# A change to a kernel

A Trainium2 kernel in Tile. Each change is traced through the code before it is run; then its result is given, and at the end why.

## The inputs

From the reference program:

~~~python
D_MODEL = 1024
BATCH = 1
SEQ = 1024
DEPTH = 1
SSM_D_INNER = D_MODEL
SSM_HEAD_DIM = 64
SSM_HEADS = SSM_D_INNER // SSM_HEAD_DIM
SSM_GROUPS = 4
SSM_D_STATE = 128
SSM_CONV = 4
SSM_CHUNK = 128
SSM_CONV_DIM = SSM_D_INNER + 2 * SSM_GROUPS * SSM_D_STATE
SB_HEAD_DIM = 128
SB_HEADS = 4
SB_QBLK = 128
NSA_HEAD_DIM = 64
NSA_Q_HEADS = 8
NSA_KV_HEADS = 2
CMP_STRIDE = 16
CMP_LEN = 2 * CMP_STRIDE
SEL_BLOCK = 64
N_SEL = 8
WINDOW = 512
NSA_QBLK = 32
D_FF = 11 * D_MODEL // 4
FFN_CONV = 3
NORM_EPS = 1e-6
NEG = -1e30
BIG = 1e30
IN_SPLIT_SIZES = (SSM_D_INNER, SSM_CONV_DIM, SSM_HEADS, 3 * SB_HEADS * SB_HEAD_DIM,
                  NSA_Q_HEADS * NSA_HEAD_DIM, 6 * NSA_KV_HEADS * NSA_HEAD_DIM, 3 * NSA_Q_HEADS, 3 * D_MODEL)
D_IN = sum(IN_SPLIT_SIZES)
kernel_name = "hybrid_ssd_stickbreak_nsa_block"
~~~

The reference program's inputs, by name, type and shape:

~~~text
x: float32 [1, 1024, 1024]
pre_mix_norm: float32 [1, 1024]
w_in: float32 [1, 1024, 9000]
ssm_conv_w: float32 [1, 4, 2048]
ssm_conv_b: float32 [1, 2048]
ssm_dt_bias: float32 [1, 16]
ssm_a_log: float32 [1, 16]
ssm_d: float32 [1, 16]
ssm_norm: float32 [1, 1024]
cmp_pos_k: float32 [1, 32, 64]
cmp_w1_k: float32 [1, 2048, 64]
cmp_w2_k: float32 [1, 64, 64]
cmp_pos_v: float32 [1, 32, 64]
cmp_w1_v: float32 [1, 2048, 64]
cmp_w2_v: float32 [1, 64, 64]
w_br_ssm: float32 [1, 1024, 1024]
w_br_sb: float32 [1, 512, 1024]
w_br_nsa: float32 [1, 512, 1024]
w_out: float32 [1, 1024, 1024]
post_mix_norm: float32 [1, 1024]
pre_ffn_norm: float32 [1, 1024]
ffn_w_up: float32 [1, 1024, 5632]
ffn_conv_w: float32 [1, 3, 5632]
ffn_conv_b: float32 [1, 5632]
ffn_w_down: float32 [1, 2816, 1024]
post_ffn_norm: float32 [1, 1024]
~~~

## The kernel

This version passes the check below. Parts that the changes do not touch are left out, as marked.

~~~python
import itertools
from contextlib import ExitStack, nullcontext
import numpy as np
import concourse.bass as bass
import concourse.tile as tile
from concourse import mybir
from concourse._compat import with_exitstack
F32 = mybir.dt.float32
R32 = mybir.dt.float32r
BF = mybir.dt.bfloat16
AF = mybir.ActivationFunctionType
OP = mybir.AluOpType
AX = mybir.AxisListType.X
PSUM = bass.MemoryType.PSUM
DRAM = bass.MemoryType.DRAM
# ... lines 16 to 22 left out
PV_PRE, PV_FFN, PV_SSM, PV_D, PV_CW, PV_CB, PV_FW, PV_FB, PV_PM, PV_PF = np.cumsum(
    [0, 8, 8, 8, 8, 64, 16, 132, 44, 8]).tolist()
PV_N = PV_PF + 8
C_TI, C_MD, C_ME, C_TS, C_NT, C_SM = [128 * i for i in range(6)]
C_N = 7 * 128
SWAP = 32, 127
def consts():
# ... lines 30 to 33 left out
    key[list(SWAP)] = SWAP[::-1]
# ... lines 35 to 63 left out
    bias = b.reshape(2, 4, 8, 128, 64).transpose(0, 2, 3, 1, 4).reshape(16, 128, 256)
# ... lines 65 to 69 left out
    add = np.where(valid, np.where(forced, f(1e30), f(0)), f(NEG)).astype(f)
    fa = np.stack([fac, add], 1).reshape(8, 128, 32).transpose(1, 0, 2).reshape(128, 256)
    some = (p >= 31).astype(f)[:, None]
    return dict(c_tab=tab, c_aug=aug, c_qa=qa.reshape(128, 192), c_bias=np.ascontiguousarray(bias),
                c_fa=np.ascontiguousarray(fa), c_some=some)
def layout(a):
# ... lines 76 to 85 left out
    x = g.pop("x")[0]
# ... lines 87 to 135 left out
DOWN = [(0, 2), (2, 4)]
LAST = [(0, 512), (512, 768), (768, 1024)]
START_GATES = 1
N_GATES = 12
SB_GATES = (12, 14, 16, 18, 22, 24)
SB_LATE = 24
NSA_FILL = (2, 0)
NSA_SLOTS = 9
NSA_LAG = 3
NSA_EARLY = 32
NSA_LEAD = 0
NSA_SWITCH = (10, 1)
# ... lines 148 to 156 stand in the diff
U0_BUFS = 6
U1_BUFS = 2
SNAPS = 6
OSQ = 6
ORDER7 = (1, 2, 6, 7, 5, 4, 3)
N_FIRST = 4
SB_SLO = 1
SB_WLO = 0
O_POOL = (0, 2)
# ... lines 166 to 169 left out
def trunk(ctx: ExitStack, tc: tile.TileContext, A: dict, outT: bass.AP, dbg=None):
    nc = tc.nc
    act = nc.scalar.activation
    V, P = nc.vector, nc.gpsimd
    in_order = [False]
    def pe(f):
        def g(*a, **k):
            i = f(*a, **k)
            return tc.keep_in_program_order(i) if in_order[0] else i
        return g
    mm, tr = pe(nc.tensor.matmul), pe(nc.tensor.transpose)
    def fl(ap):
        return ap.bitcast(F32)
    cp = ctx.enter_context(tc.tile_pool(name="const", reuse_waits="tile", bufs=1))
    dram = ctx.enter_context(tc.tile_pool(name="scratch", reuse_waits="tile", bufs=1, space=DRAM))
    wp = ctx.enter_context(tc.tile_pool(name="w", reuse_waits="tile", bufs=1))
# ... lines 186 to 188 left out
    tp = mixers.enter_context(tc.tile_pool(name="tables", side="right", reuse_waits="tile", bufs=1))
# ... lines 190 to 195 left out
    ident = cp.tile([128, 128], F32, name="ident")
    tri_i = tab[:, C_TI:C_TI + 128]
# ... lines 198 to 200 left out
    def rsqrt_mean(r, v, ps, n):
        act(r, ps, AF.Ln, scale=1.0 / n, bias=eps)
        V.tensor_scalar(v, ps, 1.0 / n, EPS, op0=OP.mult, op1=OP.add)
        act(r, r, AF.Exp, scale=-0.5)
        V.tensor_tensor(v, v, r, op=OP.mult)
        V.scalar_tensor_tensor(v, v, -0.5, r, op0=OP.mult, op1=OP.mult)
        return V.scalar_tensor_tensor(r, v, 1.5, r, op0=OP.add, op1=OP.mult)
    def sigmoid(dst, src):
        act(dst, src, AF.Exp, scale=-1.0)
        act(dst, dst, AF.Ln, bias=1.0)
        act(dst, dst, AF.Exp, scale=-1.0)
    def pvc(base, i, n=1):
        return pv[:, base + i:base + i + n]
    scr = {}
    def scratch(name, shape):
        scr[name] = dram.tile(shape, F32, name=name, tag=name)
        return scr[name]
    y_d = scratch("y_d", [16 * 128, T])
    g_d = scratch("g_d", [24 * 128, T])
    x1_d = scratch("x1_d", [DM, T])
    if dbg is not None:
        dbg.update(scr)
    def load_w(src, n, tiles=None, raw=None):
# ... lines 224 to 229 left out
        for c in range(0, n, w):
            s = slice(c, c + w)
            (V if tiles else P).tensor_tensor(lo[:, s], raw[:, s], fl(hi[:, s]), op=OP.subtract)
        return hi, lo
    def fm_unit(pool, w, rhs, nk, halves=(0, 1)):
        hi, lo = w
        out = []
        for h in halves:
            ps = pool.tile([128, 512], F32, name="dense", tag="dense")
            for k in range(nk):
                s = slice(k * 128, (k + 1) * 128)
                for a, b in ((hi, 0), (hi, 1), (lo, 0)):
                    mm(ps, a[:, s], rhs(k, h)[b], start=k == 0 and a is hi and b == 0, stop=k == nk - 1 and a is lo)
            out.append(ps)
        return out
    def half_unit(pool, w, rhs, nk, h, out):
        ps = pool.tile([128, 512], F32, name="dense", tag="dense")
        out.append(ps)
        hi, lo = w
        for k in range(nk):
            s = slice(k * 128, (k + 1) * 128)
            for a, b in ((hi, 0), (hi, 1), (lo, 0)):
                mm(ps, a[:, s], rhs(k, h)[b], start=k == 0 and a is hi and b == 0, stop=k == nk - 1 and a is lo)
            yield
    def hs(h):
        return slice(h * 512, (h + 1) * 512)
    def conv(o, h, ps, taps, bias, halo):
        n = len(taps) - 1
        act(o, ps, AF.Identity, bias=bias, scale=taps[0])
# ... lines 259 to 264 left out
    st1 = ctx.enter_context(ExitStack())
    hx = ExitStack()
    hp = hx.enter_context(tc.tile_pool(name="hT", reuse_waits="tile", bufs=1))
    h_hi = hp.tile([128, 8, T], R32, name="h_hi")
    h_lo = hp.tile([128, 8, T], R32, name="h_lo")
    psd = st1.enter_context(tc.tile_pool(name="psd", reuse_waits="tile", bufs=2, space=PSUM))
    psa = st1.enter_context(tc.tile_pool(name="psa", reuse_waits="tile", bufs=1, space=PSUM))
    def h_rhs(k, h):
        s = slice(h * 512, (h + 1) * 512)
# ... lines 274 to 281 left out
    def ps_o():
        return ps_("o")
    def ps_b(dt=F32):
# ... lines 285 to 288 left out
    xp = early.enter_context(tc.tile_pool(name="xt", side="right", reuse_waits="tile", bufs=1))
# ... lines 290 to 292 left out
    tmw = start.enter_context(tc.tile_pool(name="tm_w", side="right", reuse_waits="tile", bufs=1))
    n1 = ExitStack()
    n1p = n1.enter_context(tc.tile_pool(name="n1", side="right", reuse_waits="tile", bufs=1))
# ... lines 296 to 350 left out
    def ps_d():
        return psd.tile([128, 512], F32, name="dense", tag="dense")
    def norm(h, ss):
        ps = ps_d()
        for n in range(4):
            mm(ps[:, n:n + 1], ss[:, n * 128:(n + 1) * 128], ones[:, 0:1], start=True, stop=True)
        rt, rq = [n1p.tile([128, 4], F32, name=f"r{n}", bufs=2) for n in "tq"]
        factor.append(rsqrt_mean(rt, ps[:, 4:8], ps[:, 0:4], DM))
        V.tensor_scalar(rq, rt, 0.125, None, op0=OP.mult)
        rb = n1p.tile([128, 4, 128], F32, name="rb")
        act(rb, rt[:, :, None].to_broadcast([128, 4, 128]), AF.Copy)
        r = ps_b()
        for n in range(4):
            tr(r[:, n * 128:(n + 1) * 128], rb[:, n, :], ident)
        return rq, r
# ... lines 366 to 378 left out
        for n, ps in enumerate(itertools.chain(*pss)):
# ... lines 380 to 391 left out
    def unit_steps(u, evict):
        w = load_w(A["wfm"][u], 1024)
        for h in range(2):
            ps, = fm_unit(psd, w, h_rhs, 8, halves=(h,))
            evict(h, ps)
            yield
    def fine_steps(u, evict):
        w = load_w(A["wfm"][u], 1024)
        for h in range(2):
            out = []
            yield from half_unit(psd, w, h_rhs, 8, h, out)
            evict(h, out[0])
    class Fill:
        def __init__(self, *gens):
            self.g = itertools.chain(*gens)
        def take(self, n):
            for _ in itertools.islice(self.g, n):
                pass
# ... lines 410 to 413 left out
    def weights7(wx, src0, src1, n):
        raws = []
        for m, src in enumerate((src0, src1)):
# ... lines 417 to 419 left out
            raws.append(raw)
        a11, a12, a21, a22 = [r[:, s] for r in raws for s in (slice(0, n), slice(n, 2 * n))]
# ... lines 422 to 424 left out
        P.tensor_tensor(wlo, raws[0], fl(whi), op=OP.subtract)
# ... lines 426 to 428 left out
        u3, u1, u2, u4 = [x[:, s] for x in (f31, f24) for s in (slice(0, n), slice(n, 2 * n))]
        P.tensor_tensor(u1, a21, a22, op=OP.add)
        P.tensor_tensor(u2, u1, a11, op=OP.add)
        P.tensor_tensor(u4, u2, a12, op=OP.add)
        act(h24, f24, AF.Copy)
        P.tensor_tensor(l24, f24, fl(h24), op=OP.subtract)
        P.tensor_tensor(u3, a11, a21, op=OP.add)
        act(h31, f31, AF.Copy)
        P.tensor_tensor(l31, f31, fl(h31), op=OP.subtract)
        act(ahi, a22, AF.Copy)
        P.tensor_tensor(alo, a22, fl(ahi), op=OP.subtract)
        lo, up = slice(0, n), slice(n, 2 * n)
        return {1: (whi[:, lo], wlo[:, lo]), 2: (whi[:, up], wlo[:, up]), 3: (h24[:, up], l24[:, up]),
                4: (ahi, alo), 5: (h31[:, up], l31[:, up]), 6: (h24[:, lo], l24[:, lo]), 7: (h31[:, lo], l31[:, lo])}
    def product(ps, w, rhs, q, first):
        hi, lo = w[q]
        for k, b in enumerate(rhs[q]):
            s = slice(k * 128, (k + 1) * 128)
            for n, (x, y) in enumerate(((hi, b[0]), (hi, b[1]), (lo, b[0]))):
                mm(ps, x[:, s], y, start=first and k == 0 and n == 0, stop=k == len(rhs[q]) - 1 and n == 2,
                   skip_group_check=True)
# ... lines 450 to 454 left out
    gp = hx.enter_context(tc.tile_pool(name="gp", reuse_waits="tile", bufs=2))
    def gates(j0, j1, steps=unit_steps):
        for j in range(j0, j1):
            def evict(h, ps):
                e = gp.tile([128, 512], F32, name="gate_e")
                sigmoid(e, ps)
                nc.sync.dma_start(g_d[j * 128:(j + 1) * 128, hs(h)], e)
            yield from steps(U_GATE + j, evict)
    s_d = scratch("s_d", [24 * 128, T])
    def ssm_units():
        wx = early.enter_context(tc.tile_pool(name="wx0", side="right", reuse_waits="tile", bufs=2))
        ev = early.enter_context(tc.tile_pool(name="ev", side="right", reuse_waits="tile", bufs=2))
# ... lines 467 to 485 left out
        for q, m in itertools.product(range(4), (0, 2, 1)):
            u0 = 6 * q + 2 * m
            halos = [ev.tile([128, 4], F32, name="halo", bufs=4) for _ in range(2)]
            def evict(n, h, ps):
                o = ev.tile([128, 512], F32, name="o")
                if m < 2:
                    cu = q * 4 + 2 * m + n
                    conv(o, h, ps, [pvc(PV_CW, 4 * cu + 3 - d) for d in range(4)], pvc(PV_CB, cu), halos[n])
                act(o, o if m < 2 else ps, AF.Silu)
                nc.sync.dma_start(s_d[(u0 + n) * 128:(u0 + n + 1) * 128, hs(h)], o)
            w = weights7(wx, A["wfm"][U_SSM + u0], A["wfm"][U_SSM + u0 + 1], 512)
            x, y, z, v = ps_d(), ps_s(), ps_t(), (ps_o, ps_b)[m % 2]()
# ... lines 498 to 510 left out
            evict(1, 0, v)
            V.tensor_tensor(z, z, s3, op=OP.subtract)
            evict(1, 1, z)
            product(x, w, rhs, 3, False)
            evict(0, 1, x)
    ssm_units()
    tc.keep_in_program_order(nc.scalar.preload_act_table_set(TABLE))
    early.close()
    both = ExitStack()
    keep = both.enter_context(tc.tile_pool(name="keep", side="right", reuse_waits="tile", bufs=1))
    dte = keep.tile([128, 2, 8, 16], F32, name="dte")
    dta = keep.tile([128, 8, 16], F32, name="dta")
# ... lines 523 to 529 stand in the diff
    V.tensor_copy(mask_d, tab[:, C_MD:C_MD + 128])
    nsa = ExitStack()
    nsa_stage(nc, tc, nsa, locals())
    nsa.close()
    hd = both.enter_context(tc.tile_pool(name="sb_ssd", side="right", reuse_waits="tile", bufs=2))
    def row_t(dt=F32):
        return hd.tile([128, 512], dt, name="row", bufs=26)
    def ssm_rows(q, ns, row=row_t):
        for n in ns:
            r = []
            for h in range(2):
                r.append(row())
                nc.sync.dma_start(r[h], s_d[(6 * q + n) * 128:(6 * q + n + 1) * 128, hs(h)])
            ssm[q].append(r)
# ... lines 544 to 549 left out
    lop = st2.enter_context(tc.tile_pool(name="lo", reuse_waits="tile", bufs=1))
    third = both.enter_context(tc.tile_pool(name="third", side="right", reuse_waits="tile", bufs=2))
# ... lines 552 to 564 left out
def nsa_stage(nc, tc, es, env):
    E = L(env)
    A, act, V, P, mm, tr, fl = E.A, E.act, E.V, E.P, E.mm, E.tr, E.fl
    ident, ps_s, ps_t, ps_o, ps_b, ps_tb = E.ident, E.ps_s, E.ps_t, E.ps_o, E.ps_b, E.ps_tb
    kp = es.enter_context(tc.tile_pool(name="nsa_k", reuse_waits="tile", bufs=1))
# ... lines 570 to 584 left out
    mask_e = kp.tile([128, 128], BF, name="mask_e")
    V.tensor_copy(mask_e, E.tab[:, C_ME:C_ME + 128])
    start = ExitStack()
    tmw = start.enter_context(tc.tile_pool(name="tm_w2", side="right", reuse_waits="tile", bufs=1))
    early = ExitStack()
    wk = early.enter_context(tc.tile_pool(name="nsa_w", side="right", reuse_waits="tile", bufs=1))
    ks_ = ExitStack()
    kt = ks_.enter_context(tc.tile_pool(name="nsa_kt", side="right", reuse_waits="tile", bufs=1))
# ... lines 593 to 603 left out
    ck = ck_.enter_context(tc.tile_pool(name="cmp", reuse_waits="tile", bufs=1))
    pos = ck.tile([128, 2, 2, 8, 2], F32, name="pos")
    nc.sync.dma_start(pos.rearrange("p s b l q -> p (s b l q)"), A["pos"])
    half = [slice(0, 64), slice(64, 128)]
    for s in range(2):
# ... lines 609 to 614 left out
        def evict(h, ps):
            for b, g, q in itertools.product(range(2), range(2), range(2)):
                V.tensor_tensor(kk[b][half[q], :, g * 64 + h * 32:g * 64 + (h + 1) * 32],
                                ps[half[g]].rearrange("p (c l q) -> p q l c", l=8, q=2)[:, q],
                                pos[half[g], s, b, :, q, None].to_broadcast([64, 8, 32]), op=OP.add)
        for _ in E.unit_steps(E.U_CMP + s, evict):
            pass
        ph = ps_o()
# ... lines 623 to 625 left out
        e = ck.tile([128, 64], F32, name="ce", bufs=2)
        E.sigmoid(e[:127], ph[:127, :64])
        V.tensor_tensor(e[:127], ph[:127, :64], e[:127], op=OP.mult)
        pt = ps_b()
        tr(pt[:64, :127], e[:127], ident[:127, :127])
        ht = ck.tile([64, 2, 2, 64], F32, name="ht", bufs=2)
        V.memset(ht, 0.0)
        for d in range(2):
            V.tensor_copy(ht[:, :, d, 1:64], pt[:64, :128].rearrange("p (g n) -> p g n", g=2)[:, :, :63])
        pk = ps_b()
# ... lines 636 to 641 left out
        for g in range(2):
            dst = (KC if s == 0 else VC)[g]
            P.memset(dst, 0.0)
# ... lines 645 to 647 left out
    kg = es.enter_context(tc.tile_pool(name="nsa_kg", reuse_waits="tile", bufs=1))
# ... lines 649 to 651 left out
    kx = kx_.enter_context(tc.tile_pool(name="nsa_kx", reuse_waits="tile", bufs=1))
# ... lines 653 to 683 left out
    fill = E.Fill(E.gates(START_GATES, N_GATES, E.fine_steps))
# ... lines 685 to 692 left out
    act(da, da, AF.Exp, scale=-1.0)
    act(da, da, AF.Ln, bias=1.0)
# ... lines 695 to 701 left out
    wk = es.enter_context(tc.tile_pool(name="nsa_q", reuse_waits="tile", bufs=2))
# ... lines 703 to 705 left out
    def compressed(g, i):
# ... lines 707 to 717 left out
        ps = pq[:, 256:]
        for a in range(2):
            mm(ps[:, a * 128:(a + 1) * 128], qT[:, a, :], KC[g], start=True, stop=True)
        bias = wk.tile([128, 256], F32, name="cbias")
# ... lines 722 to 724 left out
        V.tensor_tensor(ps, ps, bias, op=OP.add)
# ... lines 726 to 754 left out
        pt = ps_b()
# ... lines 756 to 760 left out
        po = pt[:, 256:]
# ... lines 762 to 782 left out
    def maxima(g, i):
# ... lines 784 to 787 left out
        for h in range(4):
            for a in range(2):
# ... lines 790 to 792 left out
                for n, (c0, c1) in enumerate(parts):
# ... lines 794 to 796 left out
                    last = c1 == hi
# ... lines 798 to 804 left out
                    yield
        pz = ps_t()
        p3 = pz[:, :256].bitcast(BF)
        m = pz[:, 256:264].rearrange("p (h a) -> p h a", a=2)
        V.tensor_reduce(m, mx, axis=AX, op=OP.max)
# ... lines 810 to 813 left out
        for _ in range(MM_LAG):
            yield
        for h in range(4):
            tr(p3[96:128, h * 128:(h + 1) * 128], MM[:, h, :], ident_b)
        V.tensor_copy(Q1[96:128, :], p3[96:128])
    def attend():
        run = []
        def score(g, i, a, kb):
            Q1, Q2, _ = res[g, i]
            pz = ps_s()
            ks = slice(kb * 128, (kb + 1) * 128)
# ... lines 825 to 827 left out
            act(w.rearrange("p h q -> p (h q)"), pz, AF.Exp)
            if kb == i:
                P.affine_select(w, w, pattern=[[0, 4], [1, 128]], compare_op=OP.is_ge, fill=0.0, base=0,
                                channel_multiplier=-1)
            elif a == 1 and kb == i - 4:
                P.affine_select(w, w, pattern=[[0, 4], [-1, 128]], compare_op=OP.is_ge, fill=0.0, base=-1,
# ... lines 834 to 838 left out
            P.tensor_tensor(lo, wf, fl(hi), op=OP.subtract)
            return hi, lo
        def value(w, g, i, a, kb):
            k0 = max(0, i - 4) if a else 0
            if kb == k0:
                po[0] = ps_o()
            hi, lo = w
            mm(po[0][:65], V_hi[:, kb, a, g], hi, start=kb == k0, stop=False)
            mm(po[0][:65], V_lo[:, kb, a, g], hi, start=False, stop=False)
            mm(po[0][:65], V_hi[:, kb, a, g], lo, start=False, stop=kb == i)
            if kb == i:
                oT = wk.tile([128, 512], F32, name="oT", bufs=2)
                act(oT[:65], po[0][:65], AF.Copy)
                later.append((1, lambda: merge(oT, g, i, a)))
        def merge(oT, g, i, a):
            y = res[g, i][2]
            pb = ps_s()
            pbv = pb[:, :4 * 66].rearrange("p (h d) -> p h d", h=4)
            for h in range(4):
                tr(pbv[:, h, 0:65], oT[:65, h * 128:(h + 1) * 128], ident[:65, :65])
# ... lines 859 to 861 left out
            V.tensor_tensor(pbv[:, :, 0:64], pbv[:, :, 0:64], f[:, :, None].to_broadcast([128, 4, 64]), op=OP.mult)
            V.tensor_tensor(y, y, pbv[:, :, 0:64], op=OP.add)
            if a == 1:
                later.append((2, lambda: finish(g, i, y)))
        def finish(g, i, y):
            pt = ps_s()
            yf = y.rearrange("p h d -> p (h d)")
            for a in range(2):
                tr(pt[:, a * 128:(a + 1) * 128], yf[:, a * 128:(a + 1) * 128], ident)
            yT = wk.tile([128, 2, 128], F32, name="yT", bufs=1)
            act(yT.rearrange("p a b -> p (a b)"), pt[:, :256], AF.Copy)
            r0 = (12 + 2 * g) * 128
            nc.sync.dma_start(E.y_d[r0:r0 + 256, i * 128:(i + 1) * 128].rearrange("(a p) q -> p a q", p=128), yT)
        po, later, wait = [None], [], []
        while True:
            b = yield
            now = [f for n, f in later if n == 0]
            later[:] = [(n - 1, f) for n, f in later if n > 0]
            wait.append(b and (score(*b), *b))
            for f in now:
                f()
            b = yield
            if len(wait) > NSA_LAG:
                b = wait.pop(0)
# ... lines 886 to 889 left out
    E.in_order[0] = True
    att = attend()
    next(att)
    for n in range(-2, 17):
# ... lines 894 to 904 left out
        blocks = [None] * lead + [next(it) if (m + 1) * nb // cnt > m * nb // cnt else None for m in range(cnt)]
# ... lines 906 to 908 left out
        for m, b in enumerate(blocks):
# ... lines 910 to 914 left out
            idle = next(ga, 0) == 0
            ready = n != 7 or m >= NSA_SWITCH[0]
            if ready:
                idle = next(gb, 0) == 0 and idle
            fill.take(NSA_FILL[0] if b is None else NSA_FILL[1] + idle)
            next(att)
            if ready:
                next(gb, 0)
        for _ in itertools.chain(ga, gb):
            pass
    df = E.dta.rearrange("p c h -> p (c h)")
    ps = ps_b()
    for n, lhs in enumerate((E.tri_i, E.ones, E.tab[:, C_TS:C_TS + 128])):
        mm(ps[:, n * 128:(n + 1) * 128], lhs, df, start=True, stop=True)
    fc = "p c h -> p (c h)"
    act(E.acu.rearrange(fc), ps[:, :128], AF.Copy)
    act(E.eac.rearrange(fc), ps[:, :128], AF.Exp)
    act(E.eend.rearrange(fc), ps[:, 128:256], AF.Exp)
    te = E.dte[:, 1].rearrange(fc)
    act(te, ps[:, 256:384], AF.Exp)
    V.tensor_tensor(te, te, E.dte[:, 0].rearrange(fc), op=OP.mult)
# ... lines 936 to 942 stand in the diff
    E = L(env)
# ... lines 944 to 950 stand in the diff
        def ev_q(c, ps):
            act(q_hi[c], ps, AF.Copy, scale=SB_SCALE)
            V.scalar_tensor_tensor(q_lo[c], ps, SB_SCALE, fl(q_hi[c]), op0=OP.mult, op1=OP.subtract)
        def ev_k(c, ps):
            act(k_hi[c], ps, AF.Copy)
            V.tensor_tensor(k_lo[c], ps, fl(k_hi[c]), op=OP.subtract)
            hi, lo, src = [x.rearrange("p (t k) -> p t k", k=128) for x in (k_hi[c], k_lo[c], ps)]
            for m, n in (SWAP, SWAP[::-1]):
                act(hi[:, :, m], src[:, :, n], AF.Copy)
                V.tensor_tensor(lo[:, :, m], src[:, :, n], fl(hi[:, :, m]), op=OP.subtract)
        def ev_v(c, ps):
# ... lines 962 to 965 left out
                act(vs[:, :, m], src[:, :, n], AF.Copy)
            pt = E.psd.tile([128, 512], F32, name="dense", tag="dense")
            for j in range(4):
                s = slice(j * 128, (j + 1) * 128)
                tr(pt[:, s], vT[:, s], ident)
            act(v_hi[c], pt, AF.Copy)
            V.tensor_tensor(v_lo[c], pt, fl(v_hi[c]), op=OP.subtract)
        for n, ev in enumerate((ev_q, ev_k, ev_v)):
# ... lines 974 to 980 stand in the diff
        def cols(kb):
            j = kb - 4 * c
            return j, min(max(j, 0) * 128, 256), slice(kb % 4 * 128, (kb % 4 + 1) * 128)
        def strict(x, kb):
            j, c0, _ = cols(kb)
            if j >= 0:
                dg = slice(c0, (j + 1) * 128)
                V.tensor_tensor(x[:, dg], x[:, dg], E.sb_mask[:, 256 - (dg.stop - c0):], op=OP.min)
        def score(kb):
# ... lines 990 to 997 left out
            act(a[:, c0:], a[:, c0:], AF.Exp)
            act(a[:, c0:], a[:, c0:], AF.Ln, bias=1.0)
# ... lines 1000 to 1003 left out
            st[kb] = pz, a, z
        def carry(kb):
            _, c0, _ = cols(kb)
            pz, a, _ = st[kb]
            if kb < top:
                b0 = cols(kb + 1)[1]
                row = a[SWAP[0]:SWAP[0] + 1, b0:]
                V.tensor_tensor(row, row, st[kb + 1][0][0:1, b0:], op=OP.subtract)
            s_hi = tl("s_hi", R32)
            s_lo = tl("s_lo", R32)
            act(s_hi[:, c0:], a[:, c0:], AF.Copy)
            (P if SB_SLO else V).tensor_tensor(s_lo[:, c0:], a[:, c0:], fl(s_hi[:, c0:]), op=OP.subtract)
            mm(pz[:, c0:], E.neg_tri_r, s_hi[:, c0:], start=True, stop=False)
            mm(pz[:, c0:], E.neg_tri_r, s_lo[:, c0:], start=False, stop=True)
        def value(kb):
            _, c0, ks = cols(kb)
            pz, _, z = st[kb]
            V.tensor_tensor(z[:, c0:], z[:, c0:], pz[:, c0:], op=OP.add)
            act(z[:, c0:], z[:, c0:], AF.Exp)
            strict(z, kb)
            w_hi = tl("w_hi", R32)
            w_lo = tl("w_lo", R32)
            act(w_hi[:, c0:], z[:, c0:], AF.Copy)
            (P if SB_WLO else V).tensor_tensor(w_lo[:, c0:], z[:, c0:], fl(w_hi[:, c0:]), op=OP.subtract)
            for n, (l, r) in enumerate(((v_hi, w_hi), (v_lo, w_hi), (v_hi, w_lo))):
                last[0] = mm(po[:, c0:], l[kb // 4][:, ks], r[:, c0:], start=kb == top and n == 0, stop=kb == 0 and n == 2,
                   skip_group_check=True)
        for n in range(top + 3):
            for f, m in ((carry, n - 1), (value, n - 2), (score, n)):
# ... lines 1033 to 1039 stand in the diff
        gens = [chain(h, 1, ps_s, ps_o, *qkv), chain(h, 0, ps_t, ps_b, *qkv)]
        n = m = i = 0
        while gens:
            for x in list(gens):
                if len(gens) == 2 and x is gens[1] and n % 2:
                    continue
                if next(x, 0) == 0:
                    gens.remove(x)
                m += SB_FILL[h]
                fill.take(int(m))
                m -= int(m)
                i += 1
                if late and i > SB_LATE:
                    with tc.issue_after(last[0].ins):
                        late.take(2)
            n += 1
    last = [None]
    st = [[] for _ in range(4)]
    E.Fill(project(0, st[0])).rest()
    cut = SB_GATES
    for h in range(4):
        more = [project(h + 1, st[h + 1])] if h < 3 else []
        if h == 3:
            E.ssm_rows(0, range(6))
        fill = E.Fill(*more, E.gates(cut[h], cut[h + 1], E.fine_steps))
        late = E.Fill(E.gates(cut[4], cut[5], E.fine_steps)) if h == 3 else None
        attend(h, fill, late, *st[h])
        fill.rest()
    with tc.issue_after(last[0].ins):
        late.rest()
def ssd_stage(nc, tc, es, env):
    E = L(env)
    A, act, V, P, mm, tr, fl = E.A, E.act, E.V, E.P, E.mm, E.tr, E.fl
# ... lines 1073 to 1143 stand in the diff
            r = wk.tile([128, 4], F32, name="r")
# ... lines 1145 to 1172 stand in the diff
            hi, lo = [yb.tile([128, T], R32, name=f"y{n}{k}") for n in ("hi", "lo")]
            nc.sync.dma_start(fl(lo), E.y_d[(k0 + k) * 128:(k0 + k + 1) * 128, :])
            act(hi, fl(lo), AF.Copy)
            V.tensor_tensor(lo, fl(lo), fl(hi), op=OP.subtract)
            out.append([(hi[:, E.hs(h)], lo[:, E.hs(h)]) for h in range(2)])
        return out
    class Bank:
        def tile(self, *a, **k):
            return ps_s()
    def branch(br, k0, src, ys):
        ys = ys or rows(k0)
        ahead = [E.load_w(A[src][0], 512)]
        for j in range(8):
            w = ahead.pop()
            if j < 7:
                ahead.append(E.load_w(A[src][j + 1], 512))
            for h in range(2):
                e = E.row_t()
                nc.sync.dma_start(e, E.g_d[(br * 8 + j) * 128:(br * 8 + j + 1) * 128, E.hs(h)])
                out = []
                yield from E.half_unit(Bank(), w, lambda k, h: ys[k][h], 4, h, out)
                if br == 2:
                    d = E.part[h, j] = E.lo_t(F32)
                    V.tensor_tensor(d, out[0], e, op=OP.mult)
                else:
                    V.tensor_tensor(e, out[0], e, op=OP.mult)
                    P.tensor_tensor(E.part[h, j], E.part[h, j], e, op=OP.add)
    held = E.ssm
    gens = [None] * 4
    E.ssm_rows(1, range(4), E.third_t)
# ... lines 1203 to 1222 stand in the diff
    A, act, V, P, mm, tr, fl, pvc = E.A, E.act, E.V, E.P, E.mm, E.tr, E.fl, E.pvc
    load_w, fm_unit = E.load_w, E.fm_unit
    mp = es.enter_context(tc.tile_pool(name="hi", reuse_waits="tile", bufs=1))
    def hi_t(dt=R32):
        return mp.tile([128, 512], dt, name="hi", bufs=16)
    lo_t = E.lo_t
    mix, h2 = {}, {}
    hs = E.hs
    br = ExitStack()
    bt = br.enter_context(tc.tile_pool(name="br", reuse_waits="tile", bufs=2))
    E.st1.close()
    psd = es.enter_context(tc.tile_pool(name="psd2", reuse_waits="tile", bufs=6, space=PSUM))
    psn = es.enter_context(tc.tile_pool(name="psn", reuse_waits="tile", bufs=2, space=PSUM))
    for j0 in range(0, 8, 2):
        two = []
        for j in (j0, j0 + 1):
# ... lines 1239 to 1241 left out
            two.append((j, w, e))
        for h in range(2):
            for j, w, e in two:
                ps, = fm_unit(psd, w, lambda k, h: E.ys[k, h], 8, halves=(h,))
                b = e[:, hs(h)]
                V.tensor_tensor(b, ps, b, op=OP.mult)
                P.tensor_tensor(b, E.part[h, j], b, op=OP.add)
# ... lines 1249 to 1254 left out
    up_ = es.enter_context(tc.tile_pool(name="up", side="right", reuse_waits="tile", bufs=U_BUFS))
    op2 = es.enter_context(tc.tile_pool(name="o", reuse_waits="tile", bufs=1))
# ... lines 1257 to 1259 left out
    ow = op.enter_context(tc.tile_pool(name="ow", reuse_waits="tile", bufs=2))
    rows, w_o = [], {}
    for h in range(2):
        o = [x_t(F32) for _ in range(8)]
        rows.append(o)
        def sumsq(sums, src, eng=V):
            sq = ow.tile([128, 512], F32, name="osq", bufs=OSQ)
            act(sq, src, AF.Square)
            if sums[0] is None:
                sums[0] = sq
            else:
                eng.tensor_tensor(sums[0], sums[0], sq, op=OP.add)
        def sum_up(sqs, n):
            mm(sums[0], E.ones, sqs[n], start=n == 0, stop=n == 7, skip_group_check=True)
        def rstd(*sums):
            ps = psn.tile([128, 512], F32, name="psn", tag="psn")
            for n, (ss,) in enumerate(sums):
                mm(ps, E.ones, ss, start=n == 0, stop=n == len(sums) - 1)
            return factor(ps, ss)
        def factor(ps, ss):
            V.tensor_scalar(ss, ps, 1.0 / DM, EPS, op0=OP.mult, op1=OP.add)
            act(ps, ps, AF.Ln, scale=1.0 / DM, bias=E.eps)
            act(ps, ps, AF.Exp, scale=-0.5)
# ... lines 1283 to 1294 left out
        ss, st = [None], [None]
        sums, sqs = [], []
        if h == 1:
            sums.append(psn.tile([128, 512], F32, name="psn", tag="psn"))
        for j in range(8):
            x = ow.tile([128, 512], F32, name="ox", bufs=8)
            nc.sync.dma_start(x, A["xT"][j * 128:(j + 1) * 128, hs(h)])
            V.scalar_tensor_tensor(o[j], o[j], pvc(PV_PM, j), r, op0=OP.mult, op1=OP.mult)
            e = P if j in O_POOL else V
            e.tensor_tensor(o[j], o[j], x, op=OP.add)
            if h == 0:
                sumsq(st if j in O_POOL else ss, o[j], e)
            else:
                sq = ow.tile([128, 512], F32, name="osq", bufs=OSQ)
                act(sq, o[j], AF.Square)
                sqs.append(sq)
                sum_up(sqs, j)
            nc.sync.dma_start(E.x1_d[j * 128:(j + 1) * 128, hs(h)], o[j])
        r = rstd(ss, st) if h == 0 else factor(sums[0], ow.tile([128, 512], F32, name="osq", bufs=OSQ))
        for j in range(9):
            if j < 8:
                i = V.scalar_tensor_tensor(o[j], o[j], pvc(PV_FFN, j), r, op0=OP.mult, op1=OP.mult)
# ... lines 1317 to 1319 left out
            if j > 0:
                hi, lo = h2[h, j - 1]
                if j - 1 in H_POOL:
                    P.tensor_tensor(lo, o[j - 1], fl(hi), op=OP.subtract)
# ... lines 1324 to 1327 left out
    wx = wx_.enter_context(tc.tile_pool(name="wx", reuse_waits="tile", bufs=2))
    fw = es.enter_context(tc.tile_pool(name="ffn", side="right", reuse_waits="tile", bufs=1))
    def bank():
# ... lines 1331 to 1335 left out
    m_d = E.scratch("m_d", [NFF * 128, T])
    m7_d = E.scratch("m7_d", [4 * len(DOWN7) // 2 * 7 * 128, 512])
    def conv(u, h, ps, st):
        s = u % 2
        if h == 0:
            st["halo", s] = halos[:, 4 * (u % 16):4 * (u % 16) + 4]
        st[s, h] = up_.tile([128, 512], F32, name=f"u{s}", bufs=(U0_BUFS, U1_BUFS)[s])
        E.conv(st[s, h], h, ps, [pvc(PV_FW, 3 * u + 2 - d) for d in range(3)], pvc(PV_FB, u), st["halo", s])
        if s == 0:
            act(ps, st[0, h], AF.Gelu_apprx_tanh)
# ... lines 1346 to 1369 left out
    later = []
    def combine(p, b11, b12, b21, b22):
# ... lines 1372 to 1377 left out
        def two():
# ... lines 1379 to 1394 left out
    def up_pair(f, rhs, between=None):
        st = {}
# ... lines 1397 to 1402 left out
        V.tensor_tensor(y, y, s1, op=OP.add)
# ... lines 1404 to 1410 left out
        V.tensor_tensor(s2, z, s2, op=OP.subtract)
# ... lines 1412 to 1414 left out
        V.tensor_tensor(v, v, s2, op=OP.add)
        conv(2 * f + 1, 0, v, st)
        V.tensor_tensor(z, z, s3, op=OP.subtract)
# ... lines 1418 to 1457 left out
        V.tensor_tensor(lo, whole, fl(hi), op=OP.subtract)
# ... lines 1459 to 1473 left out
    def down7(c, sets, w0=None):
        def product2(ps, q, n, first):
            hi, lo = w[q]
            for k in range(2):
                s = slice((2 * n + k) * 128, (2 * n + k + 1) * 128)
                b = sets[k][q]
                for m, (x, y) in enumerate(((hi, b[0]), (hi, b[1]), (lo, b[0]))):
                    mm(ps, x[:, s], y, start=first and k == 0 and m == 0, stop=k == 1 and m == 2,
                       skip_group_check=True)
# ... lines 1483 to 1526 left out
    last = len(DOWN) - 1
    f0, nf = DOWN[last]
    ms = [[None, None] for _ in range(nf)]
    ws = []
    def w_split(j, place):
        ws.append(load_w(A[f"wdn{last}"][j], 512, place, up_.tile([128, 512], F32, name="snap", bufs=SNAPS)))
    for k in range(nf):
        ms[k][0] = m_split(f0 + k, 0)
# ... lines 1535 to 1537 left out
        ms[k][1] = m_split(f0 + k, 1)
# ... lines 1539 to 1541 left out
    x1p = es.enter_context(tc.tile_pool(name="x1", reuse_waits="tile", bufs=1))
# ... lines 1543 to 1547 left out
    def norm_rows(ss, W):
        n = W // 128
        ps, r = [psn.tile([128, 512], F32, name="psn", tag="psn") for _ in range(2)]
# ... lines 1551 to 1554 left out
        rb = up_.tile([128, 512], F32, name="u1", bufs=U1_BUFS)
# ... lines 1556 to 1560 left out
        ps = ps[:, :W]
        v = up_.tile([128, 512], F32, name="u1", bufs=U1_BUFS)[:, :W]
        act(v, ps, AF.Identity, scale=1.0 / DM, bias=E.eps)
        act(ps, ps, AF.Ln, scale=1.0 / DM, bias=E.eps)
        act(ps, ps, AF.Exp, scale=-0.5)
        V.tensor_tensor(v, v, ps, op=OP.mult)
        V.scalar_tensor_tensor(v, v, -0.5, ps, op0=OP.mult, op1=OP.mult)
        V.scalar_tensor_tensor(ps, v, 1.5, ps, op0=OP.add, op1=OP.mult)
        return ps
    def start_norm(h, s, ss, norm):
        W = s.stop - s.start
# ... lines 1572 to 1578 left out
    for s0, s1 in LAST:
        h = s0 // 512
        s = slice(s0 - h * 512, s1 - h * 512)
        W = s1 - s0
# ... lines 1583 to 1617 left out
def kernel(**inputs):
# ... lines 1619 to 1623 left out
    A = {k: nc.dram_tensor("in_" + k, v.shape, mybir.dt.from_np(v.dtype), kind="ExternalInput").ap()
# ... lines 1625 to 1630 left out
~~~

## The check

Each version is built for the chip and then run in the instruction-level simulator with its race detector on. The run must end, and the outputs must be finite and agree with the reference within bounds. A version can fail by a data race, a semaphore race, a deadlock, NaN or inf, wrong values, a read of memory that it has not written, or a refusal by the build. The simulator fills memory that was never written with NaN and refuses most reads of bytes that still belong to an earlier tile. Tile gives a tile its slot at its first write; tiles of one tag take their slots in the order in which the code first writes them, while other ready work may be reordered; a deadlock over slots is found when the kernel is built.

## Change 1, to the kernel above

~~~diff
--- before.py
+++ after.py
@@ -148,9 +148,9 @@
 MM_LAG = 3
 SB_FILL = (2.2, 2.2, 2.2, 2)
 SSD_AT = (0, 1, 8, 9)
-SSD_LEAD = 2
-SSD_FILL = 3
-DEC_BUFS = 4
+SSD_FROM = 2
+SSD_FILL = 2, 1, 1
+SSD_LATE = 0, 0
 X_BUFS = 36
 W_BUFS = (3, 4, 4)
 U_BUFS = 4
@@ -523,7 +523,10 @@
     acu = keep.tile([128, 8, 16], F32, name="acu")
     eac = keep.tile([128, 8, 16], F32, name="eac")
     eend = keep.tile([128, 8, 16], F32, name="eend")
-    ac_d = scratch("ac_d", [8, 16, 128])
+    ac_d = dram.tile([3, 8, 16, 128], BF, name="ac_d", tag="ac_d")
+    sel = keep.tile([24, 8], BF, name="sel")
+    V.tensor_tensor(sel, ident[0:24, 0:8], ident[0:24, 8:16], op=OP.add)
+    V.tensor_tensor(sel, sel, ident[0:24, 16:24], op=OP.add)
     ident_b = keep.tile([128, 128], BF, name="ident_b")
     V.tensor_copy(ident_b, ident)
     mask_d = keep.tile([128, 128], BF, name="mask_d")
@@ -936,7 +939,12 @@
     tr(ps[:, 384:512], E.acu.rearrange(fc), ident)
     ac = wk.tile([128, 128], F32, name="ac", bufs=1)
     act(ac, ps[:, 384:512], AF.Copy, scale=-1.0)
-    nc.sync.dma_start(E.ac_d.rearrange("c h t -> (c h) t"), ac)
+    for n in range(3):
+        b = wk.tile([128, 128], BF, name="ab", bufs=3)
+        act(b, ac, AF.Copy)
+        nc.sync.dma_start(E.ac_d[n].rearrange("c h t -> (c h) t"), b)
+        if n < 2:
+            V.tensor_tensor(ac, ac, b, op=OP.subtract)
     E.in_order[0] = False
     fill.rest()
 def sb_stage(nc, tc, es, env):
@@ -944,7 +952,7 @@
     A, act, V, P, mm, tr, fl = E.A, E.act, E.V, E.P, E.mm, E.tr, E.fl
     ident, ps_s, ps_t, ps_o, ps_b = E.ident, E.ps_s, E.ps_t, E.ps_o, E.ps_b
     row_t = E.row_t
-    wk = es.enter_context(tc.tile_pool(name="sb_w", reuse_waits="tile", bufs=2))
+    wks = [es.enter_context(tc.tile_pool(name=f"sb_w{c}", reuse_waits="tile", bufs=2)) for c in range(2)]
     def project(h, res):
         res.extend([row_t(R32) for _ in range(2)] for _ in range(6))
         q_hi, q_lo, k_hi, k_lo, v_hi, v_lo = res
@@ -974,7 +982,7 @@
             yield from E.fine_steps(E.U_SB + 3 * h + n, ev)
     def chain(h, c, ps_z, ps_out, q_hi, q_lo, k_hi, k_lo, v_hi, v_lo):
         def tl(nm, dt=F32, bufs=None):
-            return wk.tile([128, 512], dt, name=nm, tag=f"{nm}{c}", bufs=bufs)
+            return wks[c].tile([128, 512], dt, name=nm, bufs=bufs)
         po = ps_out()
         top = 4 * c + 3
         st = {}
@@ -1033,7 +1041,7 @@
                 if 0 <= m <= top:
                     f(top - m)
                     yield
-        y = wk.tile([128, 512], F32, name="ysb", bufs=2)
+        y = wks[1].tile([128, 512], F32, name="ysb", bufs=2)
         act(y, po, AF.Copy)
         nc.sync.dma_start(E.y_d[(8 + h) * 128:(9 + h) * 128, c * 512:(c + 1) * 512], y)
     def attend(h, fill, late, *qkv):
@@ -1073,71 +1081,71 @@
     ident, ps_s, ps_t, ps_o, ps_b, pvc = E.ident, E.ps_s, E.ps_t, E.ps_o, E.ps_b, E.pvc
     wk = es.enter_context(tc.tile_pool(name="ssd_w", reuse_waits="tile", bufs=2))
     yb = es.enter_context(tc.tile_pool(name="ssd_y", reuse_waits="tile", bufs=1))
-    marks = []
     def scan(q, x0, x1, B, C):
         xs = x0, x1
         state = wk.tile([128, 4, 64], F32, name="state")
-        bank_b, bank_o = (E.ps_d, E.ps_d) if q % 2 else (ps_b, ps_o)
         sf = state.rearrange("p h d -> p (h d)")
         hs = slice(4 * q, 4 * q + 4)
-        def decay(c):
-            d = wk.tile([128, 4, 128], F32, name="dec", bufs=DEC_BUFS)
-            nc.sync.dma_start(d, E.ac_d[c:c + 1, hs, :].to_broadcast([128, 4, 128]))
-            return d
+        ac = wk.tile([24, 512], BF, name="ac")
+        nc.sync.dma_start(ac, E.ac_d[:, :, hs, :].rearrange("a c h t -> (a c) (h t)"))
         def front(c):
             h, cs = c // 4, slice(c % 4 * 128, (c % 4 + 1) * 128)
-            dec = ahead.pop(0)
+            pseg = E.ps_d()
+            mm(pseg, E.sel[:, c:c + 1].to_broadcast([24, 128]), ac, start=True, stop=True)
+            dec = wk.tile([128, 4, 128], F32, name="dec", bufs=3)
+            for n in range(4):
+                act(dec[:, n], pseg[:, n * 128:(n + 1) * 128], AF.Relu,
+                    bias=E.acu[:, c, 4 * q + n:4 * q + n + 1])
+            df = dec.rearrange("p h t -> p (h t)")
+            act(df, df, AF.Exp, scale=-1.0)
+            ce = None
+            if c > 0:
+                ce = wk.tile([128, 4, 128], F32, name="ce", bufs=3)
+                act(ce.rearrange("p h t -> p (h t)"), pseg, AF.Exp, scale=-1.0)
+                P.tensor_tensor(ce, ce, C[h][:, None, cs].to_broadcast([128, 4, 128]), op=OP.mult)
             pt = ps_t()
             for n in range(2):
                 tr(pt[:, n * 128:(n + 1) * 128], xs[n][h][:, cs], ident)
             tr(pt[:, 256:384], B[h][:, cs], ident)
             mm(pt[:, 384:512], B[h][:, cs], C[h][:, cs], start=True, stop=True)
-            for n in range(4):
-                act(dec[:, n], dec[:, n], AF.Relu, bias=E.acu[:, c, 4 * q + n:4 * q + n + 1])
-            df = dec.rearrange("p h t -> p (h t)")
-            act(df, df, AF.Exp, scale=-1.0)
-            xd = wk.tile([128, 2, 4, 64], F32, name="xd", bufs=4)
+            Bc = wk.tile([128, 2, 128], F32, name="Bc", bufs=3)
+            V.tensor_tensor(Bc[:, 1], pt[:, 384:512], E.tri_i, op=OP.mult)
+            act(Bc[:, 0], pt[:, 256:384], AF.Copy)
+            xd = wk.tile([128, 2, 4, 64], F32, name="xd", bufs=3)
             V.tensor_tensor(xd, pt[:, None, :256].rearrange("p a (h d) -> p a h d", h=4).to_broadcast([128, 2, 4, 64]),
                             E.dte[:, :, c, hs, None].to_broadcast([128, 2, 4, 64]), op=OP.mult)
-            Bc = wk.tile([128, 2, 128], F32, name="Bc", bufs=4)
-            V.tensor_tensor(Bc[:, 1], pt[:, 384:512], E.tri_i, op=OP.mult)
-            act(Bc[:, 0], pt[:, 256:384], AF.Copy)
-            P.tensor_tensor(dec, dec, Bc[:, 1:2, :].to_broadcast([128, 4, 128]), op=OP.mult)
-            return c, h, cs, xd, dec, Bc
-        def back(c, h, cs, xd, W, Bc):
-            pb = bank_b()
+            V.tensor_tensor(dec, dec, Bc[:, 1:2, :].to_broadcast([128, 4, 128]), op=OP.mult)
+            return c, h, cs, xd, dec, ce, Bc
+        def carry(c, h, cs, xd, W, ce, Bc):
+            bank = (ps_o if q % 2 else ps_b)()
+            po = [bank[(n % 2) * 64:(n % 2 + 1) * 64, (n // 2) * 128:(n // 2 + 1) * 128] for n in range(4)]
             if c > 0:
-                mm(pb[:, :256], C[h][:, cs], sf, start=True, stop=True)
-                yi = wk.tile([128, 4, 64], F32, name="yi")
-                V.tensor_tensor(yi, pb[:, :256].rearrange("p (h d) -> p h d", h=4),
-                                E.eac[:, c, hs, None].to_broadcast([128, 4, 64]), op=OP.mult)
+                for n in range(4):
+                    mm(po[n], state[:, n, :], ce[:, n, :], start=n < 2, stop=False, skip_group_check=True)
             if c < 7:
-                pst = pb[:, 256:512]
-                mm(pst, Bc[:, 0, :], xd[:, 1].rearrange("p h d -> p (h d)"), start=True, stop=True)
+                pst = bank[:, 256:512]
+                mm(pst, Bc[:, 0, :], xd[:, 1].rearrange("p h d -> p (h d)"), start=c == 0, stop=True,
+                   skip_group_check=True)
                 if c == 0:
                     V.tensor_copy(sf, pst)
                 else:
                     P.tensor_tensor(state, state, E.eend[:, c, hs, None].to_broadcast([128, 4, 64]), op=OP.mult)
                     V.tensor_tensor(sf, sf, pst, op=OP.add)
-            po = bank_o()
+            return bank, po
+        def back(bank, po, c, h, cs, xd, W, ce, Bc):
             for n in range(4):
-                o = po[(n % 2) * 64:(n % 2 + 1) * 64, (n // 2) * 128:(n // 2 + 1) * 128]
-                last = mm(o, xd[:, 0, n, :], W[:, n, :], start=n < 2, stop=c == 0, skip_group_check=True)
-            if c > 0:
-                yf = yi.rearrange("p h d -> p (h d)")
-                for n in range(2):
-                    ns = slice(n * 128, (n + 1) * 128)
-                    last = mm(po[:, ns], yf[:, ns], ident, start=False, stop=True, skip_group_check=True)
-            marks.append(last)
+                mm(po[n], xd[:, 0, n, :], W[:, n, :], start=False, stop=True, skip_group_check=True)
             for n in range(2):
                 x = xs[n][h][:, cs]
-                V.scalar_tensor_tensor(x, x, pvc(PV_D, 2 * q + n), po[:, n * 128:(n + 1) * 128],
+                V.scalar_tensor_tensor(x, x, pvc(PV_D, 2 * q + n), bank[:, n * 128:(n + 1) * 128],
                                        op0=OP.mult, op1=OP.add)
         def norm(h):
             zs = [z[h] for z in held[q][4:]]
             for n, z in enumerate(zs):
                 P.tensor_tensor(xs[n][h], xs[n][h], z, op=OP.mult)
                 act(z, xs[n][h], AF.Square)
+            later.append([SSD_LATE[0], sums, h, zs])
+        def sums(h, zs):
             ps = ps_t()
             for m, n in itertools.product(range(4), range(2)):
                 mm(ps[:, m:m + 1], zs[n][:, m * 128:(m + 1) * 128], E.ones[:, 0:1], start=n == 0, stop=n == 1)
@@ -1145,28 +1153,44 @@
             E.rsqrt_mean(r, ps[:, 4:8], ps[:, 0:4], 256)
             rb = zs[0]
             act(rb.rearrange("p (n t) -> p n t", t=128), r[:, :, None].to_broadcast([128, 4, 128]), AF.Copy)
+            later.append([SSD_LATE[1], out, h, zs, ps])
+        def out(h, zs, ps):
             for m in range(4):
                 ms = slice(m * 128, (m + 1) * 128)
-                tr(ps[:, ms], rb[:, ms], ident)
+                tr(ps[:, ms], zs[0][:, ms], ident)
             for n, z in enumerate(zs):
                 V.scalar_tensor_tensor(z, xs[n][h], pvc(PV_SSM, 2 * q + n), ps, op0=OP.mult, op1=OP.mult)
                 hi, lo = [(E.third_t if q % 2 else E.row_t)(R32) for _ in range(2)]
                 act(hi, z, AF.Copy)
                 V.tensor_tensor(lo, z, fl(hi), op=OP.subtract)
                 E.ys[2 * q + n, h] = hi, lo
-        ahead = [decay(0), decay(1)]
+            if h == 1 and q < 2:
+                E.ssm_rows(q + 2, (4, 5))
+        later = []
         st = front(0)
         yield
         for c in range(8):
             new = front(c + 1) if c < 7 else None
-            back(*st)
-            if c < 6:
-                ahead.append(decay(c + 2))
-            if c == 4:
-                norm(0)
+            yield
+            two = carry(*st)
+            yield
+            back(*two, *st)
+            if c % 4 == 3:
+                norm(c // 4)
             yield
             st = new
-        norm(1)
+            for x in list(later):
+                x[0] -= 1
+                if x[0] < 0:
+                    later.remove(x)
+                    x[1](*x[2:])
+        while later:
+            yield
+            for x in list(later):
+                x[0] -= 1
+                if x[0] < 0:
+                    later.remove(x)
+                    x[1](*x[2:])
     def rows(k0):
         out = []
         for k in range(4):
@@ -1203,20 +1227,25 @@
     y_nsa = rows(12)
     E.ssm_rows(1, (4, 5))
     fill = E.Fill(branch(2, 12, "wb_nsa", y_nsa), branch(1, 8, "wb_sb", None))
-    for n in range(SSD_AT[-1] + 12):
+    E.in_order[0] = True
+    n = 0
+    while n == 0 or any(gens):
         if n == 6:
             E.ssm_rows(2, range(4))
         if n == 7:
             E.ssm_rows(3, range(4), E.third_t)
         for q, at in enumerate(SSD_AT):
-            if n >= at:
-                if n == at:
-                    gens[q] = scan(q, *held[q][:4])
-                if next(gens[q], 0) == 0 and q < 2 and len(held[q + 2]) < 6:
-                    E.ssm_rows(q + 2, (4, 5))
-                if n < at + 9:
-                    with tc.issue_after(marks[-SSD_LEAD].ins) if len(marks) >= SSD_LEAD else nullcontext():
-                        fill.take(SSD_FILL)
+            if n == at:
+                gens[q] = scan(q, *held[q][:4])
+            if gens[q]:
+                for m in range(3 if n > at else 1):
+                    if next(gens[q], 0) == 0:
+                        gens[q] = None
+                        break
+                    if n >= SSD_FROM:
+                        fill.take(SSD_FILL[m])
+        n += 1
+    E.in_order[0] = False
     fill.rest()
 def tail_stage(nc, tc, es, env):
     E = L(env)
~~~

### Trace

1. The hunks, in order.
 - Constants: `SSD_LEAD`, `DEC_BUFS` go; `SSD_FROM`, a triple `SSD_FILL` and `SSD_LATE = 0, 0` come.
 - `ac_d` becomes a BF DRAM tile [3,8,16,128]; `sel` [24,8] BF is built from `ident`.
 - NSA tail: `ac` is cut into three BF pieces through `ab` (3 slots) and three DMAs.
 - `sb_w` becomes two pools; tags lose their chain suffix; `ysb` sits in pool 1.
 - `scan`: decay comes from a matmul into a `ps_d` bank; new `ce`; `back` splits into `carry` and `back` over one `ps_o`/`ps_b` bank; `norm` splits into `norm`, `sums`, `out`; three yields per chunk.
 - Driver: a while loop, up to three steps per scan, PE in program order, no `marks`.

2. `sel`: `ident[0:24,0:8] + ident[0:24,8:16] + ident[0:24,16:24]` gives 1 where row % 8 equals the column. The load `"a c h t -> (a c) (h t)"` puts piece a of chunk c in row 8a+c. Strides merge: a steps 8·2048 elements, c 2048; h and t are contiguous, so a row is 512 values. `sel[:, c:c+1]` broadcast to [24,128] sums rows c, 8+c, 16+c. Both operands are BF on partitions 0–23 and the output is one 512-column FP32 bank. The stationary step of 0 lies inside the column-step range that the Trainium skill gives for fast weight load.

3. Are three pieces enough? `act(b, ac, AF.Copy)` then `ac - b` twice leaves about 24 bits, near FP32. `pseg` is minus acu over t; Relu with bias acu(s), then Exp with scale -1, gives the decay the removed DMA fed. `ab` has three slots for three trips, and the DRAM tile is tracked, so the scan's load follows all three writes.

4. Inter-chunk term: old code scaled Cᵀ·state by `eac` and transposed it. New `ce` = exp(acu(t))·C, and `mm(po[n], state[:, n, :], ce[:, n, :])` gives [64 d,128 t] at partitions 0 or 64, the layout `xd[:, 0, n, :]` by `W` has. The algebra agrees. `ce` is None only for c = 0, where `carry` skips it. GpSimd touches only SBUF there.

5. Suspicion: do accumulate flags in the shared bank hold up?
 - c = 0: `pst` has start=True over 128 partitions, clearing the bank's bits in all four quadrants and setting columns 256–511. `back(0)` writes columns 0–255 with start=False onto clear bits, so it overwrites.
 - c = 1 to 6: n = 0 clears quadrants 0–1 and n = 1 clears 2–3; n = 2, 3 overwrite columns 128–255; `pst` with start=False meets clear bits and overwrites. `back` then accumulates only on columns 0–255.
 - c = 7: no `pst`; the rest is the same.
 This needs PE order, which `E.in_order[0] = True` supplies through the wrapped `mm`. The zero-region rule in the Trainium skill (bank × quadrants written) supports it.

6. V reads `pst` while `back` may write the same bank: same-bank accesses by two engines within one tile are serialised. State: `carry` reads it, then GpSimd scales, then V adds; these are tracked on one tile, in code order.

7. Timing of the loop. Scan q does front(0) at n = at. At n = at+1+c it does front(c+1), carry(c), back(c). norm(0) is at at+4; `sums` starts at+5, before front(5); `out` starts at+6, because `list(later)` is a copy and the appended entry waits. norm(1) is at at+8; at at+9 the first step runs `sums`, the second `out` and ends. q = 0 ends at n = 9, q = 1 at 10; q = 2 starts at 8, q = 3 at 9, so `any(gens)` never drops early.

8. Deadlock question: `sums` keeps a `ps_t` bank while PE, in program order, must first run front(5) of the same scan and a front of the other scan. The slot count stands in an omitted line. Yet in `chain`, carry(n) subtracts row 0 of the older `ps_t` tile from `a`, which is computed from score(n)'s tile, so passing code needs at least two. Scan 0 holds from n = 5 to the start of n = 6; scan 1 takes its hold at n = 6 after scan 0's `out`. Only one bank is ever held; fronts recycle the other, whose readers are V and ACT and need no later PE work. Slots come from a free pool rather than by strict rotation, so the held bank is not demanded.

9. Output banks: even scans use `ps_b`, odd `ps_o`. Scan 0's last back is at n = 8, scan 2's first carry at n = 9; scans 1 and 3 shift by one. Each bank is read before its scan's next carry. `pseg` has two `psd` slots, emptied by ACT alone.

10. `dec`, `xd`, `Bc`, three slots each for two scans: during scan 0's turn it holds c and c+1, scan 1 holds one: three. At n = 8 scan 0 makes no front before scan 2's front(0). `ce` is no heavier. `state` and `ac` have two: scan 2 writes `ac` at 8 after scan 0's last read at 7, and `state` at 9 after 8.

11. `row`, 26 slots. Start: 12 for q = 0 plus 4. At n = 6: 14 live after B[0], C[0] die, plus 8 for q = 2 is 22; `out` peaks at 23 and returns to 22. At n = 9: 18 after the results, plus 4 is 22. At n = 10: 8 results, 12 for q = 2 and 4 for q = 3 is 24. Two remain for `e`, and a held `e` is freed by earlier PE work. `third` peaks near 16 at n = 7, matching the end of scan 3 in the old order; its count stands in an omitted line.

12. Are `held[2][4:]` and `held[3][4:]` present in time? `out` with h == 1 appends them at n = 9 and 10; norm(0) of those scans reads at 12 and 13. That is before use.

13. `marks` and `issue_after` are removed, but they were ordering hints; data waits come from tile tracking.

14. `wks`: names without a tag act as tags, as `f"y{n}{k}"` in a bufs=1 pool already requires. Slot bytes are unchanged. `ssd_w`: 24 KiB before (dec 8, xd 8, Bc 4, yi 2, state 2), 25 after (dec 6, ce 6, xd 6, Bc 3, state 2, ac 2); the stage total cannot be formed.

15. Weighing: no certain fault appears. The riskiest access is the start=False `pst` and `back(0)` writes, closed by the bank-wide clears in step 5 with PE order; next is the held `ps_t` bank, closed by step 8. Remaining doubt lies in unseen slot counts and space. The forecast is a pass.

Verdict before the run: it passes the check (chance of passing: 73 in 100).

### Result

The version passed the check. It also gave the right result on a Trainium2 chip.

## Why change 1 passed

A near version produced NaN or inf:

~~~text
NonfiniteError: dt.float32@dense_12830_set+256:[[512, 128], [1, 128]]_acted has 85 nonfinite elements, 0.518798828125%
~~~

From that version to this one:

~~~diff
--- before.py
+++ after.py
@@ -521,5 +521,5 @@
     dte = keep.tile([128, 2, 8, 16], F32, name="dte")
     dta = keep.tile([128, 8, 16], F32, name="dta")
-    nac = keep.tile([128, 8, 16], F32, name="nac")
+    acu = keep.tile([128, 8, 16], F32, name="acu")
     eac = keep.tile([128, 8, 16], F32, name="eac")
     eend = keep.tile([128, 8, 16], F32, name="eend")
@@ -931,5 +931,5 @@
         mm(ps[:, n * 128:(n + 1) * 128], lhs, df, start=True, stop=True)
     fc = "p c h -> p (c h)"
-    act(E.nac.rearrange(fc), ps[:, :128], AF.Copy, scale=-1.0)
+    act(E.acu.rearrange(fc), ps[:, :128], AF.Copy)
     act(E.eac.rearrange(fc), ps[:, :128], AF.Exp)
     act(E.eend.rearrange(fc), ps[:, 128:256], AF.Exp)
@@ -937,5 +937,5 @@
     act(te, ps[:, 256:384], AF.Exp)
     V.tensor_tensor(te, te, E.dte[:, 0].rearrange(fc), op=OP.mult)
-    tr(ps[:, 384:512], E.nac.rearrange(fc), ident)
+    tr(ps[:, 384:512], E.acu.rearrange(fc), ident)
     ac = wk.tile([128, 128], F32, name="ac", bufs=1)
     act(ac, ps[:, 384:512], AF.Copy, scale=-1.0)
@@ -1095,9 +1095,12 @@
             dec = wk.tile([128, 4, 128], F32, name="dec", bufs=3)
             for n in range(4):
-                act(dec[:, n], pseg[:, n * 128:(n + 1) * 128], AF.Exp, bias=E.nac[:, c, 4 * q + n:4 * q + n + 1])
+                act(dec[:, n], pseg[:, n * 128:(n + 1) * 128], AF.Relu,
+                    bias=E.acu[:, c, 4 * q + n:4 * q + n + 1])
+            df = dec.rearrange("p h t -> p (h t)")
+            act(df, df, AF.Exp, scale=-1.0)
             ce = None
             if c > 0:
                 ce = wk.tile([128, 4, 128], F32, name="ce", bufs=3)
-                act(ce.rearrange("p h t -> p (h t)"), pseg, AF.Exp)
+                act(ce.rearrange("p h t -> p (h t)"), pseg, AF.Exp, scale=-1.0)
                 P.tensor_tensor(ce, ce, C[h][:, None, cs].to_broadcast([128, 4, 128]), op=OP.mult)
             pt = ps_t()
@@ -1112,5 +1115,5 @@
             V.tensor_tensor(xd, pt[:, None, :256].rearrange("p a (h d) -> p a h d", h=4).to_broadcast([128, 2, 4, 64]),
                             E.dte[:, :, c, hs, None].to_broadcast([128, 2, 4, 64]), op=OP.mult)
-            V.scalar_tensor_tensor(dec, dec, 1.0, Bc[:, 1:2, :].to_broadcast([128, 4, 128]), op0=OP.min, op1=OP.mult)
+            V.tensor_tensor(dec, dec, Bc[:, 1:2, :].to_broadcast([128, 4, 128]), op=OP.mult)
             return c, h, cs, xd, dec, ce, Bc
         def carry(c, h, cs, xd, W, ce, Bc):
~~~

The easiest place to break is the decay for s > t. Every 128 by 128 tile is exponentiated whole, and the s > t half is zeroed only later by `E.tri_i`, through `Bc[:, 1]`. In the near version `pseg` held +acu(t) and the bias was -acu(s), so `AF.Exp` took acu(t) - acu(s). For s > t that is positive, since acu falls with t (the lines that give `dta` its sign are left out). Large gaps overflow to inf.

The message fits. The tile is `dense`, the `ps_d` name. Offset 256 with 128 columns of a 512-column row is the slice n = 2, and `_acted` marks an activation result. 85 of 16384 elements is 0.5188%. The `op0=OP.min` against 1.0 came after the activation, too late for a check on the activation's own output. Whether the clamped results would have been right is not run.

The passing lines negate the sum, so `AF.Relu` gives max(0, acu(s) - acu(t)), and `act(df, df, AF.Exp, scale=-1.0)` never exceeds 1. For s ≤ t the Relu changes nothing beyond rounding; for s > t it gives 0 and the Exp then 1, which `E.tri_i` removes. `ce` is exp(acu(t)), also bounded. The rule comes from code and message: bound an exponent before Exp.

The trace in hindsight. The forecast was right. Step 3 reached the deciding lines and said that Relu with Exp at scale -1 "gives the decay the removed DMA fed". That is true, but it never asked why the Relu is there or whether Exp can overflow. Step 15 named the `start=False` writes as riskiest instead.

The recount agrees: 25 KiB in step 14, rows of 22, 22 and 24 in step 11, the three slots in step 10, and the schedule in step 7.

Step 8 (`ps_t` slots), the `third` count in step 11 and the space total in step 14 rested on left-out lines. The pass settles those doubts for build and simulator; the correct chip run is separate evidence.

To carry over. When a decay matrix is built by Exp over a full tile and masked afterwards, check the sign of the exponent in the half to be masked, and that a clamp stands before the Exp rather than after it.
